# A change to a kernel

A Trainium2 kernel in raw Bass. Each change is traced through the code before it is run; then its result is given, and at the end why.

## The inputs

From the reference program:

~~~python
D_MODEL = 1024
BATCH = 1
SEQ = 512
DEPTH = 2
N_MIXERS = 2
N_RET = (DEPTH + 1) // 2
N_S5 = DEPTH // 2
RET_HEADS = 4
RET_DK = D_MODEL // RET_HEADS
RET_DV = 2 * RET_DK
RET_QK = RET_HEADS * RET_DK
RET_V = RET_HEADS * RET_DV
RET_PROJ = 2 * RET_QK + 2 * RET_V
RET_CHUNK = 128
ROPE_BASE = 10000.0
S5_GROUP = 16
S5_GROUPS = D_MODEL // S5_GROUP
S5_STATE = 64
DT_MIN = 1e-3
DT_MAX = 1e-1
D_FF = 2816
CONV_W = 3
EPS = 1e-6
GRID_W = 64
CTX_LEN = 256
N_FOURIER_GROUPS = 4
FOURIER_GROUP_DIM = D_MODEL // 8
FOURIER_WIDTH = N_FOURIER_GROUPS * FOURIER_GROUP_DIM
N_SGU_HEADS = 4
SGU_HEAD_DIM = D_MODEL // 8
SGU_WIDTH = N_SGU_HEADS * SGU_HEAD_DIM
CHUNK = 128
EVEN_IN_WIDTH = FOURIER_WIDTH + 2 * SGU_WIDTH
EVEN_OUT_WIDTH = FOURIER_WIDTH + SGU_WIDTH
NA_HEADS = 16
NA_HEAD_DIM = D_MODEL // NA_HEADS
WIN_H = 8
WIN_W = 16
N_MOD = 6
NEG_INF = -1e30
N_EVEN = (DEPTH + 1) // 2
N_ODD = DEPTH // 2
_drawn_inputs = setup_inputs
def setup_inputs(seed=0):
    out = dict(first_inputs(seed))
    for name, value in second_inputs(seed + 1).items():
        if name != "x":
            out[name + "_2"] = value
    return out
def setup_inputs(seed=0):
    import zlib
    import numpy as np
    out = dict(_drawn_inputs(seed))
    spreads = {}
    factors = {'s5_lam_re': 8.0,
     's5_c_im': 2.816,
     'ffn_conv_b': 5.138,
     'even_b_s_2': 3.402,
     'odd_q_g_2': 8.0,
     'odd_k_g_2': 8.0,
     'odd_rpb_2': 8.0,
     'ffn_conv_b_2': 8.0}
    for name, (base, spread) in spreads.items():
        noise = np.random.default_rng([zlib.crc32(name.encode()), seed]).standard_normal(out[name].shape)
        drawn = base * np.exp(spread * noise) if base else spread * noise
        out[name] = __import__('jax').numpy.asarray(drawn.astype(out[name].dtype))
    for name, factor in factors.items():
        out[name] = (out[name] * factor).astype(out[name].dtype)
    return out
~~~

## The kernel

This version passes the check below. Parts that the changes do not touch are left out, as marked.

~~~python
import math
from contextlib import ExitStack
import numpy as np
import concourse.bass as bass
from concourse import mybir
F = mybir.dt.float32
R = mybir.dt.float32r
I32 = mybir.dt.int32
ALU = mybir.AluOpType
ACT = mybir.ActivationFunctionType
AX = mybir.AxisListType.X
P = 128
L = 512
LC = 256
NF = 22
# ... lines 16 to 33 left out
W_FFN = {0: 64, 1: 154, 2: 240, 3: 338}
W_S5, W_GLU = 130, 138
W_EVEN, W_EVENV, W_EVENO = 220, 228, 232
W_Q, W_K, W_V, W_O = 306, 314, 322, 330
def w_ret(h):
    return 0 if h == 0 else 12 + 16 * (h - 1)
# ... lines 40 to 46 left out
        self.at = {}
# ... lines 48 to 51 left out
    def up(self, *names):
        self.n += self.step
        for name in names:
            assert self.known or name not in self.at, name
            assert not self.known or self.at[name] == self.n, name
            self.at[name] = self.n
        return self.h, self.step
    def mark(self, name):
        self.at[name] = self.n
    def of(self, name):
        if not self.known:
            return self.h, self.at.get(name, 0)
        return self.h, self.at[name]
# ... lines 65 to 67 left out
    def then_inc(self, h, k):
        return self
class Engine:
# ... lines 71 to 73 left out
    def wait_ge(self, h, v):
        if v > self.waited.get(id(h), 0):
            self.waited[id(h)] = v
            if self.e is not None:
                self.e.wait_ge(h, v)
    def matmul(self, *a, **k):
        return Nothing() if self.e is None else self.e.matmul(*a, **k)
    def transpose(self, *a, **k):
        return Nothing() if self.e is None else self.e.transpose(*a, **k)
    def activation(self, *a, **k):
        return Nothing() if self.e is None else self.e.activation(*a, **k)
    def tensor_tensor(self, *a, **k):
        return Nothing() if self.e is None else self.e.tensor_tensor(*a, **k)
# ... lines 87 to 92 left out
    def scalar_tensor_tensor(self, *a, **k):
        return Nothing() if self.e is None else self.e.scalar_tensor_tensor(*a, **k)
# ... lines 95 to 98 left out
    def reciprocal(self, *a, **k):
        return Nothing() if self.e is None else self.e.reciprocal(*a, **k)
# ... lines 101 to 104 left out
class Space:
    pass
def build(nc, d):
    top = ExitStack()
    with top:
# ... lines 110 to 113 left out
        vec, act, pool, pe = (Done(sem(f"{n}_done")) for n in ("vec", "act", "pool", "pe"))
# ... lines 115 to 118 left out
        BK = [top.enter_context(nc.psum_tensor(f"bk{i}", [P, 512], F)) for i in range(8)]
        B0 = (nc.sbuf_base + 511) // 512 * 512
        END = nc.sbuf_usable_end
        def at(name, off, shape, dt=F):
            size = 4
            for n in shape[1:]:
                size *= n
            assert B0 + off + size <= END, (name, B0 + off + size - END)
            return nc.alloc_sbuf_tensor_at(name, list(shape), dt, offset=B0 + off)
        NR, NH, NA = 4, 3, 2
# ... lines 129 to 134 stand in the diff
        MODREG = 90624
        ar = [at(f"ar{i}", MODREG + 4096 * i, [P, 1024]) for i in range(NA)]
# ... lines 137 to 142 left out
        tm = [at(f"tm{i}", 122880 + 2048 * i, [P, L]) for i in range(2)]
        pr = [at(f"pr{i}", 126976 + 2048 * i, [P, L]) for i in range(2)]
        ssq = at("ssq", 131072, [P, L])
        rs = at("rs", 133120, [P, L])
        CS = 135168
        ctm = [at(f"ctm{i}", CS + 1024 * i, [P, LC]) for i in range(2)]
        cpr = [at(f"cpr{i}", CS + 2048 + 1024 * i, [P, LC]) for i in range(2)]
        cssq = at("cssq", CS + 4096, [P, LC])
        crs = at("crs", CS + 5120, [P, LC])
        Z = 141312
        def vec_of(name, i=0, n=1):
            return pv[:, PV[name] + i:PV[name] + i + n]
        def con(name):
            w = {"invf": 1, "eps": 1}.get(name, 128)
            return cst[:, CC[name]:CC[name] + w]
        def mod(ms, part, j):
            return mods[:, ms, 8 * part + j:8 * part + j + 1]
# ... lines 160 to 177 left out
        bank = [None] * 8
# ... lines 179 to 182 left out
        def gemm(e, tag, w0, n_out, nk, xh, xl, xw, t, banks, frees, pair=False):
# ... lines 184 to 229 left out
        def gemm_tok(e, tag, w0, n_tt, xh, xl, xw, banks, frees):
            u0 = open_units(tag, w0, 4)
            for q in range(4):
                u = u0 + q
                e.wait_ge(*act.of(("hi", u)))
                e.wait_ge(*vec.of(("lo", u)))
                order = [(k, tt) for k in range(2) for tt in range(n_tt)] if q < 3 else \
                        [(k, tt) for tt in range(n_tt) for k in range(2)]
                for k, tt in order:
                    kk = 2 * q + k
                    if kk == 0:
                        claim(e, banks[tt])
                    xw(e, kk)
                    b = BK[banks[tt]][:, :]
                    c = slice(k * 512, k * 512 + 512)
                    h, lo = wh[u % NH][:, c], wl[u % NH][:, c]
                    e.matmul(b, xh(kk, tt), h, start=(kk == 0), stop=False)
                    e.matmul(b, xl(kk, tt), h, start=False, stop=False)
                    mm = e.matmul(b, xh(kk, tt), lo, start=False, stop=(kk == 7))
                    names = []
                    if (k, tt) == order[-1]:
                        names.append(("unit", u))
                    if kk == 7:
                        names.append((tag, tt))
                        bank[banks[tt]] = frees(tt)
                    if names:
                        mm.then_inc(*pe.up(*names))
                yield q
        def run(g):
            for _ in g:
                pass
# ... lines 261 to 290 left out
        def mod_step(e):
# ... lines 292 to 303 left out
            for q, (ms, c) in enumerate(sets):
# ... lines 305 to 308 left out
                last = e.tensor_tensor_reduce(ttr[:, :], ar[n % NA][:, :], cB[c][:, :], 1.0, 0.0, ALU.mult, ALU.add, mods[:, ms, f:f + 1])
                last.then_inc(*vec.up(("ttr", n, len(sets) - 1 - q)))
            feed.append(("a", n))
            if f % 8 == 7:
                part = f // 8
                for ms, c in sets:
# ... lines 315 to 317 left out
                    add = e.tensor_tensor(dst, dst, vec_of(f"adab{layer}", 8 * part, 8), ALU.add)
                    if part in (1, 4):
# ... lines 320 to 323 left out
                        else:
                            gain = vec_of(("n1g" if part == 1 else "n2g") + str(layer - 2), 0, 8)
                            add = e.scalar_tensor_tensor(out=dst, in0=dst, scalar=1.0, in1=gain, op0=ALU.add, op1=ALU.mult)
                    add.then_inc(*vec.up(("mod", ms, part)))
        def need_mod(e, ms, part):
            layer = {0: 0, 1: 1, 2: 2, 4: 2, 3: 3, 5: 3}[ms]
# ... lines 330 to 341 stand in the diff
            if j == 0:
                for other, before in n.war:
                    e.wait_ge(*other.of(before))
            elif n.direct:
                if j > 1:
                    e.wait_ge(*pe.of(("ss", n.tag, j - 2)))
            elif j > 2:
                e.wait_ge(*pool.of(("ss", n.tag, j - 2)))
            e.activation(dst[:, :n.t], n.src[:, j, :n.t], ACT.Square).then_inc(*act.up(("sq", n.tag, j)))
        def norm_add(e, n, j):
            e.wait_ge(*act.of(("sq", n.tag, j)))
            e.wait_ge(*pool.now())
            e.tensor_tensor(n.ssq[:, :n.t], n.ssq[:, :n.t], n.tm[j % 2][:, :n.t], ALU.add).then_inc(*pool.up(("ss", n.tag, j)))
# ... lines 355 to 386 stand in the diff
            e.wait_ge(*vec.of(("mod", n.ms, n.parts[0])))
            if n.columns:
                if j >= 2:
                    e.wait_ge(*vec.of(("h", n.tag, j - 2)))
                e.activation(n.pr[j % 2][:, :].rearrange("p (b r c) -> p b r c", b=4, c=16),
                             n.tm[j % 2][:, :].rearrange("p (r b c) -> p b r c", b=4, c=16),
                             ACT.Identity, bias=mod(n.ms, n.parts[0], j), scale=1.0).then_inc(*act.up(("pm", n.tag, j)))
                e.wait_ge(*act.now())
                e.activation(n.hh[:, j, :], n.pr[j % 2][:, :], ACT.Copy).then_inc(*act.up(("hh", n.tag, j)))
                return
            e.activation(n.hh[:, j, :n.t], n.tm[j % 2][:, :n.t], ACT.Identity, bias=mod(n.ms, n.parts[0], j), scale=1.0).then_inc(*act.up(("hh", n.tag, j)))
        def norm_low(e, n, j):
            e.wait_ge(*act.of(("hh", n.tag, j)))
            if n.columns:
                e.tensor_tensor(n.hl[:, j, :], n.pr[j % 2][:, :], n.hh[:, j, :].bitcast(F), ALU.subtract).then_inc(*vec.up(("h", n.tag, j)))
                return
            e.scalar_tensor_tensor(out=n.hl[:, j, :n.t], in0=n.tm[j % 2][:, :n.t], scalar=mod(n.ms, n.parts[0], j), in1=n.hh[:, j, :n.t].bitcast(F),
                                   op0=ALU.add, op1=ALU.subtract).then_inc(*vec.up(("h", n.tag, j)))
# ... lines 405 to 413 left out
        def norm_act(e, n, b):
            norm_root(e, n, b)
            for j in range(8):
                norm_high(e, n, j)
        def norm_step_vec(e, n, i):
            if i == 0:
# ... lines 420 to 435 stand in the diff
            e.wait_ge(*pe.of((tag, m)))
            e.wait_ge(*vec.of(("mod", ms, part)))
            e.scalar_tensor_tensor(out=x[:, m, :t], in0=BK[b][:, :t], scalar=mod(ms, part, m), in1=x[:, m, :t],
# ... lines 439 to 466 left out
        def end(done, stage):
# ... lines 468 to 473 left out
        r.vv = at("vv", Z + 20480, [P, 4, L])
        r.sg = at("sg", Z + 28672, [P, 4, L])
        r.St = at("St", Z + 36864, [P, 4, L])
        r.O = at("O", Z + 45056, [P, 4, L])
# ... lines 478 to 481 left out
        r.k = at("k", Z + 57344, [P, L])
# ... lines 483 to 494 stand in the diff
                    if w == 0 and behind_q:
# ... lines 496 to 503 stand in the diff
                for mt in range(4):
# ... lines 505 to 512 left out
                for j in range(4):
                    claim(e, j)
                    e.wait_ge(*act.of(("vv", h, 3)))
                    for mt in range(4):
                        e.wait_ge(*vec.of(("st", h, mt)))
                        mm = e.matmul(BK[j][:, mt * 128:L], r.vv[:, mt, j * 128:j * 128 + 128], r.St[:, mt, :L - 128 * mt],
# ... lines 519 to 521 left out
            def mean(h):
                claim(e, 4)
                if h < 3:
                    e.wait_ge(*pool.of(("osum", h, 3)))
                    e.matmul(BK[4][:, :], con("one512"), ssq[:, :], start=True, stop=True).then_inc(*pe.up(("mean", h)))
                else:
                    for j in range(4):
                        e.wait_ge(*act.of(("O", h, j)))
                        mm = e.matmul(BK[4][:, :], con("one512"), r.O[:, j, :], start=(j == 0), stop=(j == 3))
                    mm.then_inc(*pe.up(("mean", h)))
# ... lines 532 to 561 stand in the diff
                if m == 1:
# ... lines 563 to 568 stand in the diff
            for j in range(8):
                norm_square(e, n_r, j, d_x[j // 4], "x")
# ... lines 571 to 578 left out
            def vv(h):
# ... lines 580 to 605 left out
            def squares(h):
                for j in range(4):
                    e.wait_ge(*vec.of(("oc", h, j)))
                    if h < 3 and j == 0:
                        e.wait_ge(*pe.of(("mean", h)))
                        e.activation(ssq[:, :], r.O[:, 0, :], ACT.Square).then_inc(*act.up(("osq", h, 0)))
# ... lines 612 to 614 left out
                    if h == 3 and j >= 2:
                        e.wait_ge(*pe.of(("var3", j - 2)))
# ... lines 617 to 623 stand in the diff
                    if h:
                        e.wait_ge(*pe.of((("out", h - 1), 7)))
                    e.activation(r.oh[:, j, :], r.O[:, j, :], ACT.Copy).then_inc(*act.up(("oh", h, j)))
# ... lines 627 to 655 left out
        def ret_vec(e):
# ... lines 657 to 682 left out
            def decayed(h):
                e.wait_ge(*d_dec.of("decay"))
                for mt in range(4):
# ... lines 686 to 689 left out
                    e.tensor_tensor(r.St[:, mt, :n], BK[4 + mt % 2][:, :n], r.D[:, h, :n], ALU.mult).then_inc(*vec.up(("st", h, mt)))
            def centred(h):
                e.wait_ge(*pe.of(("mean", h)))
# ... lines 693 to 705 stand in the diff
                    e.wait_ge(*act.of(("oh", h, j)))
                    e.tensor_tensor(r.ol[:, j, :], r.O[:, j, :], r.oh[:, j, :].bitcast(F), ALU.subtract).then_inc(*vec.up(("ol", h, j)))
# ... lines 708 to 712 left out
            def project(h):
                lo(e, last_unit(("qk", h, 0), 1, 8) + 2)
                rotate(h, 0)
                if h:
                    centred(h - 1)
# ... lines 718 to 723 stand in the diff
            def gate(h):
                for m in range(4):
# ... lines 726 to 736 left out
            for m in range(2):
                lo(e, last_unit(("out", 2), m, 4) + 2)
                add_to(e, ("out", 2), m, m % 4, X, L, 0, 2)
            centred(3)
            for m in range(2, 6):
                lo(e, last_unit(("out", 2), m, 4) + 2)
                add_to(e, ("out", 2), m, m % 4, X, L, 0, 2)
# ... lines 744 to 749 stand in the diff
        def ret_pool(e):
            e.dma_start(r.posi[:, :], d["pos"].partition_broadcast(P)).then_inc(*d_pos.up("pos"))
# ... lines 752 to 754 left out
            for h in range(3):
                e.wait_ge(*pe.of(("var", h - 1) if h else ("ms", "r")))
                for j in range(1, 4):
                    e.wait_ge(*act.of(("O", h, j)))
                    e.wait_ge(*pool.now())
                    e.tensor_tensor(ssq[:, :], r.O[:, 0, :] if j == 1 else ssq[:, :], r.O[:, j, :], ALU.add).then_inc(*pool.up(("osum", h, j)))
# ... lines 761 to 767 left out
        def ffn(tag, li, ms, x, t, hn, gh, gl, causal, nxt, prev, own=None):
# ... lines 769 to 774 left out
        def ffn_pe(e, f, beside=lambda e, *key: None):
            w0 = W_FFN[f.li]
            for bi, (j0, n) in enumerate(f.blocks):
                for j in range(j0, j0 + n):
                    beside(e, "up", j)
                    b0 = 2 * (j % 2)
                    run(gemm(e, (f.tag, "up", j), w0 + 3 * j0 + 2 * (j - j0), 2, 8, lambda k: f.hn.hh[:, k, :f.t], lambda k: f.hn.hl[:, k, :f.t],
                             h_of(f.hn), f.t, [b0, b0 + 1],
                             lambda m: (vec, ("pr", f.tag, j)) if m else (vec, ("conv", f.tag, j)), pair=(j == 0)))
                for m in gemm(e, (f.tag, "dn", bi), w0 + 3 * j0 + 2 * n, 8, n, lambda k: f.gh[:, k, :], lambda k: f.gl[:, k, :],
                              lambda e, k: e.wait_ge(*vec.of(("gl", f.tag, j0 + k))), f.t, [0, 1, 2, 3],
                              lambda m: (vec, ("x", (f.tag, "dn", bi), m))):
                    beside(e, "dn", bi, m)
            end(pe, f.tag)
        def ffn_act(e, f, beside=lambda e, *key: None):
# ... lines 790 to 817 left out
        def ffn_vec(e, f, beside=lambda e, *key: None):
# ... lines 819 to 840 left out
                    e.tensor_tensor(p[:, :t], g[:, :t], BK[b + 1][:, :t], ALU.mult).then_inc(*vec.up(("pr", f.tag, j)))
# ... lines 842 to 848 left out
        E_d = nc.dram_tensor("E_d", (8, P, 1024), F, kind="Internal").ap()
        F_d = nc.dram_tensor("F_d", (P, 8, 1024), F, kind="Internal").ap()
        K_d = nc.dram_tensor("K_d", (16, 64, 240), F, kind="Internal").ap()
        M_d = nc.dram_tensor("M_d", (P, 64, 128), F, kind="Internal").ap()
# ... lines 853 to 869 left out
        s.tt = at("tt", T0 + 25088, [P, 32, 32])
# ... lines 871 to 1078 left out
        n_s5 = norm("s5", X, L, HH, HL, 1, (0, 1), [])
        n_f1 = norm("f1", X, L, HH, HL, 1, (3, 4), [])
        s.uS = [tm[0], tm[1], pr[0], pr[1]]
        def y_banks(qr):
# ... lines 1083 to 1088 stand in the diff
                    claim(e, 4 + ri)
                for bt in (2 * qr, 2 * qr + 1):
# ... lines 1091 to 1093 left out
                    for ri in range(2):
                        for q in range(4):
                            for hf in range(2):
                                c0 = ri * 512 + q * 128 + 64 * hf
                                o = (4 * (bt % 2) + q) * 64
                                mm = e.matmul(BK[4 + ri][64 * hf:64 * hf + 64, o:o + 64], s.EB[sl][:, c0:c0 + 64],
# ... lines 1100 to 1103 left out
            def own(qr):
                for b in y_banks(qr):
                    claim(e, b)
                for i, bt in enumerate((2 * qr, 2 * qr + 1)):
                    sl = SLOT["M", bt]
                    e.wait_ge(*d_eb[sl].of(("M", bt)))
                    for gg in range(8):
                        o = (4 * i + gg // 2) * 64
                        mm = e.matmul(BK[y_banks(qr)[gg % 2]][:, o:o + 64], s.EB[sl][:, gg * 128:gg * 128 + 128], s.Ux[:, 8 * bt + gg, :],
                                      start=(i == 0 and gg < 2), stop=False)
                    mm.then_inc(*pe.up(("M", bt)))
            def out(qr):
                for i, bt in enumerate((2 * qr, 2 * qr + 1)):
# ... lines 1117 to 1119 left out
                    for q in range(4):
                        for ri, zz in ((0, s.zr), (1, s.zi)):
                            for hf in range(2):
                                rows = slice(64 * hf, 64 * hf + 64)
                                o = (4 * i + q) * 64
                                mm = e.matmul(BK[y_banks(qr)[hf]][:, o + 1:o + 64], s.EB[sl][rows, (4 * ri + q) * 128:(4 * ri + q) * 128 + 128],
# ... lines 1126 to 1220 left out
        def s5_vec(e):
# ... lines 1222 to 1267 left out
            for m in range(8):
# ... lines 1269 to 1275 left out
                xs = X[:, m, :].rearrange("p (c s) -> p s c", s=8)
                e.tensor_tensor(xs, xs, g[:, :].rearrange("p (s c) -> p s c", s=8), ALU.add).then_inc(*vec.up(("x", "glu", m)))
            end(vec, "s5")
        def s5_pool(e):
            fence(e, "ffn0")
            for n, (kind, bt) in enumerate(LOADS):
# ... lines 1282 to 1284 left out
                if kind == "E":
                    for ri in range(2):
                        e.wait_ge(*d_e[ri].of(("e", 7, ri)))
                    src = E_d[bt]
                elif kind == "M":
                    e.wait_ge(*d_m.of(("m", 7)))
                    src = M_d[:, 8 * bt:8 * bt + 8, :].rearrange("p g n -> p (g n)")
                else:
                    e.wait_ge(*d_f.of(("f", 7)))
                    src = F_d[:, bt, :]
                e.dma_start(s.EB[sl][:, :], src).then_inc(*d_eb[sl].up((kind, bt)))
            for m in range(8):
                e.wait_ge(*d_y[m // 2].of(("y", m // 2)))
                e.dma_start(s.Yf[:, m, :].rearrange("p (s c) -> p s c", s=8), Y_d[m].rearrange("(s x) (g c) -> (x g) s c", s=8, c=64)).then_inc(*d_yf[m].up(("yf", m)))
            for j in range(1, 7):
# ... lines 1300 to 1311 stand in the diff
        wsT = at("wsT", Z + 65536, [P, 4, 128])
        bsr = at("bsr", Z + 67584, [1, 4, 128])
        dc = at("dc", Z + 69632, [P, 256])
        vs = at("vs", Z + 70656, [P, 8, 4])
# ... lines 1316 to 1326 stand in the diff
            v.tag, v.x, v.t, v.ms, v.hn, v.nxt, v.nt = tag, x, t, ms, hn, nxt, t // 128
            k = 2 if t == L else 1
            v.fT = at(f"fT{tag}", Z, [P, 4, t])
            v.U = at(f"U{tag}", Z + 4096 * k, [P, 4, t])
            v.Vn = at(f"Vn{tag}", Z + 24576, [P, v.nt, 512])
            v.Ac = at(f"Ac{tag}", Z + 24576 + 4096 * k, [P, 2, v.nt, 256])
            v.dl = at(f"dl{tag}", Z + (40960 if t == L else 32768), [P, 2, v.nt, t])
# ... lines 1334 to 1343 stand in the diff
                    claim(e, b)
                    e.wait_ge(*act.of(("fu", tag, g)))
# ... lines 1346 to 1348 left out
            def over_l(g):
# ... lines 1350 to 1352 left out
                for tt in range(nt):
                    e.wait_ge(*act.of(("ac", tag, g, tt)))
                    for w in range(2):
                        n += 1
                        mm = e.matmul(BK[g][:, :t], v.Ac[:, g % 2, tt, w * 128:w * 128 + 128], v.dl[:, w, tt, :], start=(n == 1), stop=(n == 2 * nt))
# ... lines 1358 to 1369 left out
            for g in range(4):
                b = 4 + g % 2
                claim(e, b)
                for ch in range(nt):
                    e.wait_ge(*vec.of(("vv", tag, ch)))
                    e.matmul(BK[b][:, ch * 128:ch * 128 + 128], v.Vn[:, ch, g * 128:g * 128 + 128], wsT[:, g, :], start=True, stop=False)
                    mm = e.matmul(BK[b][:, ch * 128:ch * 128 + 128], con("ones")[0:1, :], bsr[0:1, g, :], start=False, stop=True)
# ... lines 1377 to 1382 left out
        def even_act(e, v, prev, early=lambda e, m: None, beside=lambda e, m: None):
# ... lines 1384 to 1428 left out
        def even_vec(e, v, early=lambda e, m: None, beside=lambda e, m: None):
# ... lines 1430 to 1476 left out
        o.O = [at(f"O{n}", Z + 65536 + 2048 * n, [P, 4, 128]) for n in range(2)]
# ... lines 1478 to 1480 left out
        o.st = at("st", MODREG + 22528, [P, 8, 4])
        o.Bh = [tm[n] for n in range(2)]
        o.ot = [at(f"ot{n}", CS + 2048 * n, [P, 512]) for n in range(2)]
        VAR = [(0, 256, 128), (256, 384, 0), (640, 256, 0)]
# ... lines 1485 to 1494 left out
        def odd_pe(e):
            def blk(key, m, t):
                i = NUM[key] + m
                b = 4 + i % 2
                claim(e, b)
# ... lines 1500 to 1512 stand in the diff
                             lambda k, tt: CL[:, k, tt * 128:tt * 128 + 128], h_of(n_co), [2 * hb, 2 * hb + 1], lambda tt: (act, ("vc", hb, tt))))
            heads("k", W_K, L, n_o)
            for hb in range(2):
                run(gemm_tok(e, ("vt", hb), W_V + 4 * hb, 4, lambda k, tt: HH[:, k, tt * 128:tt * 128 + 128],
# ... lines 1517 to 1557 left out
            def turn(m):
                claim(e, 7)
                e.wait_ge(*vec.of(("ov", 8 * m + 7)))
                for qb in range(4):
                    mm = e.transpose(BK[7][:, qb * 128:qb * 128 + 128], o.O[m % 2][:, qb, :], con("ident"))
# ... lines 1563 to 1577 left out
        def odd_act(e):
            def root(key, m, t):
# ... lines 1580 to 1582 left out
            def heads(key, t, hn, beside=None):
                for m in range(8):
                    i = NUM[key] + m
                    hi(e, last_unit(key, m, 8) + 2)
                    e.wait_ge(*pe.of((key, m)))
                    if i >= 2:
                        e.wait_ge(*vec.of(("qk",) + QK_AT[i - 2]))
                    else:
                        e.wait_ge(*vec.of(("h", "o", 7)))
                    e.activation(pr[i % 2][:, :t], BK[m % 4][:, :t], ACT.Square).then_inc(*act.up(("qs", key, m)))
# ... lines 1593 to 1602 stand in the diff
            for hb in range(2):
                for q in range(4):
# ... lines 1605 to 1649 left out
        def odd_vec(e):
            def finish(key, m, t, dst, gain):
# ... lines 1652 to 1654 left out
                e.reciprocal(s_, s_).then_inc(*vec.up())
                e.wait_ge(*vec.now())
                e.scalar_tensor_tensor(out=dst[:, m, :], in0=BK[m % 4][:, :t], scalar=vec_of(gain), in1=s_, op0=ALU.mult, op1=ALU.mult).then_inc(*vec.up(("qk", key, m)))
            def heads(key, t, dst, gain, beside=None):
                for m in range(8):
                    lo(e, last_unit(key, m, 8) + 2)
# ... lines 1661 to 1670 stand in the diff
                for q in range(4):
                    lo(e, base[("vc", hb)] + q + 2)
            heads("k", L, o.K, "kg")
# ... lines 1674 to 1689 left out
            for i in range(NI + 3):
                if i < NI:
                    h, qb, kts, nl = item(i)
                    var = VAR[0 if qb == 0 else (2 if qb == 3 else 1)][0]
# ... lines 1694 to 1745 left out
        def bias(e, h):
# ... lines 1747 to 1754 left out
        ghC, glC = at("ghC", Z, [P, 8, LC], R), at("glC", Z + 24576, [P, 8, LC], R)
        f0 = ffn("f0", 0, 0, X, L, n_f0, ghX, glX, True, n_s5, "ret")
        f1 = ffn("f1", 1, 1, X, L, n_f1, ghX, glX, True, n_fin, "s5")
        f2 = ffn("f2", 2, 2, X, L, n_f2, ghX, glE, False, n_o, "ce")
# ... lines 1759 to 1786 stand in the diff
            ret_act(e)
            tables_act(e, 0)
            norm_act(e, n_f0, 5)
# ... lines 1790 to 1803 left out
            def context(e, m):
                if m == 0:
                    for j in range(8):
                        norm_square(e, n_ce, j, d_cx, "cx")
# ... lines 1808 to 1816 stand in the diff
        def vector_program(e):
            ret_vec(e)
            norm_vec(e, n_f0)
# ... lines 1820 to 1823 left out
            end(vec, "ffn0")
            s5_vec(e)
            norm_vec(e, n_f1)
            ffn_vec(e, f1)
# ... lines 1828 to 1836 stand in the diff
        def gpsimd_program(e):
            ret_pool(e)
# ... lines 1839 to 1845 left out
            e.dma_start(v_x.dl[:, :, :, :], d["dft512"]).then_inc(*d_dl["e"].up("dft"))
# ... lines 1847 to 1986 left out
    pair = lambda v: v.reshape(32, 128).T
    conv = lambda w: np.concatenate([_cols(w[k].reshape(-1)) for k in range(3)], axis=1)
    parts = {
        "adab0": _cols(i["ada_b"][0]), "adab1": _cols(i["ada_b"][1]), "adab2": _cols(i["ada_b_2"][0]), "adab3": _cols(i["ada_b_2"][1]),
        "n1g0": _cols(i["norm1_g_2"][0]), "n1g1": _cols(i["norm1_g_2"][1]),
        "n2g0": _cols(i["norm2_g_2"][0]), "n2g1": _cols(i["norm2_g_2"][1]), "fng": _cols(i["final_norm_g"]),
        "cw0": conv(i["ffn_conv_w"][0]), "cw1": conv(i["ffn_conv_w"][1]), "cw2": conv(i["ffn_conv_w_2"][0]), "cw3": conv(i["ffn_conv_w_2"][1]),
        "cb0": _cols(i["ffn_conv_b"][0]), "cb1": _cols(i["ffn_conv_b"][1]), "cb2": _cols(i["ffn_conv_b_2"][0]), "cb3": _cols(i["ffn_conv_b_2"][1]),
# ... lines 1995 to 2017 left out
    st = np.clip(qc - 8, 0, 48)
# ... lines 2019 to 2041 left out
    pr = lambda w: w.reshape(32, 128, 16).transpose(1, 0, 2)
# ... lines 2043 to 2064 left out
~~~

## The check

Each version is built for the chip and then run in the instruction-level simulator with its race detector on. The run must end, and the outputs must be finite and agree with the reference within bounds. A version can fail by a data race, a semaphore race, a deadlock, NaN or inf, wrong values, a read of memory that it has not written, or a refusal by the build. The simulator fills memory that was never written with NaN and refuses most reads of bytes that still belong to an earlier tile.

## Change 1, to the kernel above

~~~diff
--- before.py
+++ after.py
@@ -129,6 +129,7 @@
         X = at("X", 0, [P, 8, L])
         HH = at("HH", 16384, [P, 8, L], R)
         HL = at("HL", 32768, [P, 8, L], R)
+        nst = at("nst", 49152, [P, 128])
         raw = [at(f"raw{i}", 49664 + 4096 * i, [P, 1024]) for i in range(NR)]
         wh = [at(f"wh{i}", 66048 + 4096 * i, [P, 1024], R) for i in range(NH)]
         wl = [at(f"wl{i}", 78336 + 4096 * i, [P, 1024], R) for i in range(NH)]
@@ -330,12 +331,27 @@
             while mm_.n <= layer * 48 + 8 * part + 7:
                 mod_step(e)
             e.wait_ge(*vec.of(("mod", ms, part)))
-        def norm(tag, src, t, hh, hl, ms, parts, war, direct=False, columns=False):
+        st_ = Space()
+        st_.n = 0
+        def norm(tag, src, t, hh, hl, ms, parts, war, direct=False, columns=False, b=5):
             n = Space()
             n.direct, n.columns = direct, columns
+            n.b = b
             n.tag, n.src, n.t, n.hh, n.hl, n.ms, n.parts, n.war = tag, src, t, hh, hl, ms, parts, war
-            n.tm, n.pr, n.ssq, n.rs = (tm, pr, ssq, rs) if t == L else (ctm, cpr, cssq, crs)
+            n.tm, n.pr, n.ssq = (tm, pr, ssq) if t == L else (ctm, cpr, cssq)
+            n.nt = t // 128
+            n.st = nst[:, st_.n:st_.n + n.nt]
+            st_.n += n.nt
             return n
+        def token_sums(e, b, src, w, start, stop):
+            for tt in range(src.shape[1] // 128):
+                mm = e.matmul(BK[b][:, tt:tt + 1], src[:, tt * 128:tt * 128 + 128], w, start=(start and tt == 0),
+                              stop=(stop and tt == src.shape[1] // 128 - 1))
+            return mm
+        def spread(e, b, col, n):
+            for tt in range(n):
+                mm = e.transpose(BK[b][:, tt * 128:tt * 128 + 128], col[:, tt:tt + 1].to_broadcast([P, 128]), con("ident"))
+            return mm
         def norm_square(e, n, j, done, name):
             e.wait_ge(*done.of(name))
             dst = n.ssq if j == 0 and not n.direct else n.tm[j % 2]
@@ -355,32 +371,36 @@
         def norm_sum(e, n, b):
             claim(e, b)
             bank[b] = (act, ("root", n.tag))
+            w = con("one1024")[:, 0:1]
             if n.direct:
                 for j in range(8):
                     e.wait_ge(*act.of(("sq", n.tag, j)))
-                    e.matmul(BK[b][:, :n.t], con("one1024"), n.tm[j % 2][:, :n.t], start=(j == 0),
-                             stop=(j == 7)).then_inc(*pe.up(("ss", n.tag, j), *([("ms", n.tag)] if j == 7 else [])))
+                    mm = token_sums(e, b, n.tm[j % 2][:, :n.t], w, j == 0, j == 7)
+                    mm.then_inc(*pe.up(("ss", n.tag, j), *([("ms", n.tag)] if j == 7 else [])))
                 return
             e.wait_ge(*pool.of(("ss", n.tag, 6)))
-            e.matmul(BK[b][:, :n.t], con("one1024"), n.ssq[:, :n.t], start=True, stop=False)
+            token_sums(e, b, n.ssq[:, :n.t], w, True, False)
             e.wait_ge(*act.of(("sq", n.tag, 7)))
-            e.matmul(BK[b][:, :n.t], con("one1024"), n.tm[1][:, :n.t], start=False, stop=True).then_inc(*pe.up(("ms", n.tag)))
+            token_sums(e, b, n.tm[1][:, :n.t], w, False, True).then_inc(*pe.up(("ms", n.tag)))
+        def norm_turn(e, n, b, last=None):
+            e.wait_ge(*vec.of(("rs", n.tag)))
+            spread(e, b, n.st, n.nt).then_inc(*pe.up(("turned", n.tag)))
+            assert n.b == b
+            bank[b] = (vec, last or ("xs", n.tag, 7))
         def norm_root(e, n, b):
             e.wait_ge(*d_cst.of("cst"))
             e.wait_ge(*pe.of(("ms", n.tag)))
-            for other, before in n.war:
-                e.wait_ge(*other.of(before))
-            e.activation(n.rs[:, :n.t], BK[b][:, :n.t], ACT.Sqrt, bias=con("eps"), scale=1.0).then_inc(*act.up(("root", n.tag)))
+            e.activation(n.st, BK[b][:, :n.nt], ACT.Sqrt, bias=con("eps"), scale=1.0).then_inc(*act.up(("root", n.tag)))
         def norm_inverse(e, n):
             e.wait_ge(*act.of(("root", n.tag)))
-            e.reciprocal(n.rs[:, :n.t], n.rs[:, :n.t]).then_inc(*vec.up(("rs", n.tag)))
+            e.reciprocal(n.st, n.st).then_inc(*vec.up(("rs", n.tag)))
         def norm_scaled(e, n, j):
-            e.wait_ge(*vec.of(("rs", n.tag)))
+            e.wait_ge(*pe.of(("turned", n.tag)))
             e.wait_ge(*vec.of(("mod", n.ms, n.parts[1])))
             if j >= 2:
                 e.wait_ge(*act.of(("hh", n.tag, j - 2)))
                 e.wait_ge(*vec.of(("h", n.tag, j - 2)))
-            e.scalar_tensor_tensor(out=n.tm[j % 2][:, :n.t], in0=n.src[:, j, :n.t], scalar=mod(n.ms, n.parts[1], j), in1=n.rs[:, :n.t],
+            e.scalar_tensor_tensor(out=n.tm[j % 2][:, :n.t], in0=n.src[:, j, :n.t], scalar=mod(n.ms, n.parts[1], j), in1=BK[n.b][:, :n.t],
                                    op0=ALU.mult, op1=ALU.mult).then_inc(*vec.up(("xs", n.tag, j)))
         def norm_high(e, n, j):
             e.wait_ge(*vec.of(("xs", n.tag, j)))
@@ -420,16 +440,16 @@
                 need_mod(e, n.ms, n.parts[0])
                 need_mod(e, n.ms, n.parts[1])
                 norm_inverse(e, n)
-                norm_scaled(e, n, 0)
                 return
-            if i < 8:
-                norm_scaled(e, n, i)
-            norm_low(e, n, i - 1)
+            if i < 9:
+                norm_scaled(e, n, i - 1)
+            if i > 1:
+                norm_low(e, n, i - 2)
         def norm_step_act(e, n, b, i):
             if i == 0:
                 norm_root(e, n, b)
-            else:
-                norm_high(e, n, i - 1)
+            elif i > 1:
+                norm_high(e, n, i - 2)
         def h_of(n):
             return lambda e, k: e.wait_ge(*vec.of(("h", n.tag, k)))
         def add_to(e, tag, m, b, x, t, ms, part):
@@ -483,12 +503,15 @@
         d_dec, d_pos = landing("decay"), landing("pos")
         n_r = norm("r", X, L, HH, HL, 0, (0, 1), [])
         n_f0 = norm("f0", X, L, HH, HL, 0, (3, 4), [(pe, ("var", 2)), (vec, ("ol", 3, 3)), (vec, ("rot", 3, 1)), (pe, ("var", 3))])
+        def ret_st(h):
+            return nst[:, 64 + 4 * h:68 + 4 * h]
         def ret_pe(e):
             norm_sum(e, n_r, 5)
+            norm_turn(e, n_r, 5)
             xw = h_of(n_r)
             hh = lambda k: HH[:, k, :]
             hl = lambda k: HL[:, k, :]
-            def qkv(h, behind_q=None, behind_k=None):
+            def qkv(h, behind_q=None, behind_k=None, behind_v=None):
                 for w in range(2):
                     run(gemm(e, ("qk", h, w), w_ret(h) + 2 * w, 2, 8, hh, hl, xw, L, [2 * w, 2 * w + 1],
                              lambda m: (vec, ("rotb", h, w)), pair=(h == 0 and w == 0)))
@@ -496,8 +519,10 @@
                         behind_q()
                     if w == 1 and behind_k:
                         behind_k()
-                run(gemm_tok(e, ("v", h), w_ret(h) + 4, 4, lambda k, tt: HH[:, k, tt * 128:tt * 128 + 128],
-                             lambda k, tt: HL[:, k, tt * 128:tt * 128 + 128], xw, [0, 1, 2, 3], lambda tt: (act, ("vv", h, tt))))
+                for q in gemm_tok(e, ("v", h), w_ret(h) + 4, 4, lambda k, tt: HH[:, k, tt * 128:tt * 128 + 128],
+                                  lambda k, tt: HL[:, k, tt * 128:tt * 128 + 128], xw, [0, 1, 2, 3], lambda tt: (act, ("vv", h, tt))):
+                    if q == 0 and behind_v:
+                        behind_v()
             def gate(h):
                 run(gemm(e, ("g", h), w_ret(h) + 8, 4, 8, hh, hl, xw, L, [0, 1, 2, 3], lambda m: (act, ("sg", h, m))))
             def attend(h):
@@ -532,30 +557,34 @@
                 bank[4] = (vec, ("oc", h, 3))
             def var(h):
                 claim(e, 5)
+                w = con("one512")[:, 0:1]
                 if h < 3:
                     e.wait_ge(*pool.of(("vsum", h, 3)))
-                    e.matmul(BK[5][:, :], con("one512"), ssq[:, :], start=True, stop=True).then_inc(*pe.up(("var", h)))
+                    token_sums(e, 5, ssq, w, True, True).then_inc(*pe.up(("var", h)))
                 else:
                     for j in range(4):
                         e.wait_ge(*act.of(("osq", h, j)))
-                        e.matmul(BK[5][:, :], con("one512"), pr[j % 2][:, :], start=(j == 0),
-                                 stop=(j == 3)).then_inc(*pe.up(("var3", j), *([("var", h)] if j == 3 else [])))
+                        token_sums(e, 5, pr[j % 2], w, j == 0, j == 3).then_inc(*pe.up(("var3", j), *([("var", h)] if j == 3 else [])))
                 bank[5] = (act, ("oroot", h))
+            def turned(h):
+                e.wait_ge(*vec.of(("ors", h)))
+                spread(e, 5, ret_st(h), 4).then_inc(*pe.up(("oturned", h)))
+                bank[5] = (vec, ("on", h, 3))
             def out(h):
                 return gemm(e, ("out", h), w_ret_out(h), 8, 4, lambda k: r.oh[:, k, :], lambda k: r.ol[:, k, :],
                             lambda e, k: e.wait_ge(*vec.of(("ol", h, k))), L, [0, 1, 2, 3], lambda m: (vec, ("x", ("out", h), m)))
             qkv(0)
             gate(0)
             attend(0)
-            qkv(1, lambda: mean(0), lambda: var(0))
+            qkv(1, lambda: mean(0), lambda: var(0), lambda: turned(0))
             run(out(0))
             gate(1)
             attend(1)
-            qkv(2, lambda: mean(1), lambda: var(1))
+            qkv(2, lambda: mean(1), lambda: var(1), lambda: turned(1))
             run(out(1))
             gate(2)
             attend(2)
-            qkv(3, lambda: mean(2), lambda: var(2))
+            qkv(3, lambda: mean(2), lambda: var(2), lambda: turned(2))
             gate(3)
             attend(3)
             for m in out(2):
@@ -563,6 +592,7 @@
                     mean(3)
                 if m == 5:
                     var(3)
+            turned(3)
             run(out(3))
             end(pe, "ret")
         def ret_act(e):
@@ -617,7 +647,7 @@
                     e.activation(pr[j % 2][:, :], r.O[:, j, :], ACT.Square).then_inc(*act.up(("osq", h, j)))
             def root(h):
                 e.wait_ge(*pe.of(("var", h)))
-                e.activation(rs[:, :], BK[5][:, :], ACT.Sqrt, bias=con("eps"), scale=1.0).then_inc(*act.up(("oroot", h)))
+                e.activation(ret_st(h), BK[5][:, 0:4], ACT.Sqrt, bias=con("eps"), scale=1.0).then_inc(*act.up(("oroot", h)))
             def high(h, u):
                 for j in range(4):
                     e.wait_ge(*vec.of(("og", h, j)))
@@ -693,13 +723,14 @@
                 e.wait_ge(*act.of(("O", h, 3)))
                 for j in range(4):
                     e.tensor_tensor(r.O[:, j, :], r.O[:, j, :], BK[4][:, :], ALU.subtract).then_inc(*vec.up(("oc", h, j)))
+            def inverse(h):
+                e.wait_ge(*act.of(("oroot", h)))
+                e.reciprocal(ret_st(h), ret_st(h)).then_inc(*vec.up(("ors", h)))
             def gated(h, u):
-                e.wait_ge(*act.of(("oroot", h)))
-                e.reciprocal(rs[:, :], rs[:, :]).then_inc(*vec.up(("ors", h)))
+                e.wait_ge(*pe.of(("oturned", h)))
                 for j in range(4):
-                    e.wait_ge(*vec.of(("ors", h)))
                     e.wait_ge(*act.of(("osq", h, j)))
-                    e.tensor_tensor(r.O[:, j, :], r.O[:, j, :], rs[:, :], ALU.mult).then_inc(*vec.up())
+                    e.tensor_tensor(r.O[:, j, :], r.O[:, j, :], BK[5][:, :], ALU.mult).then_inc(*vec.up(("on", h, j)))
                     e.wait_ge(*vec.now())
                     e.wait_ge(*act.of(("sg", h, j)))
                     e.tensor_tensor(r.O[:, j, :], r.O[:, j, :], r.sg[:, j, :], ALU.mult).then_inc(*vec.up(("og", h, j)))
@@ -718,6 +749,7 @@
                 lo(e, last_unit(("qk", h, 1), 1, 8) + 2)
                 rotate(h, 1)
                 if h:
+                    inverse(h - 1)
                     gated(h - 1, base[("v", h)] + 2)
                 for q in range(4):
                     lo(e, base[("v", h)] + q + 2)
@@ -744,6 +776,8 @@
             for m in range(6, 8):
                 lo(e, last_unit(("out", 2), m, 4) + 2)
                 add_to(e, ("out", 2), m, m % 4, X, L, 0, 2)
+                if m == 6:
+                    inverse(3)
             gated(3, base[("out", 3)])
             out(3)
             end(vec, "ret")
@@ -1083,6 +1117,7 @@
             return (2, 3) if qr % 2 == 0 else (6, 7)
         def s5_pe(e):
             norm_sum(e, n_s5, 5)
+            norm_turn(e, n_s5, 5)
             g = gemm(e, "s5u", W_S5, 8, 8, lambda k: HH[:, k, :], lambda k: HL[:, k, :], h_of(n_s5), L, [0, 1], lambda m: (act, ("u", m)), pair=True)
             def past(qr):
                 for ri in range(2):
@@ -1300,12 +1335,12 @@
                 norm_add(e, n_f1, j)
             end(pool, "s5")
         n_fin = norm("fin", X, L, None, None, None, None, [])
-        n_e = norm("e", X, L, HH, HL, 2, (0, 1), [], direct=True)
+        n_e = norm("e", X, L, HH, HL, 2, (0, 1), [], direct=True, b=4)
         def fin_vec(e):
             norm_inverse(e, n_fin)
             for j in range(8):
-                e.wait_ge(*vec.of(("rs", "fin")))
-                e.scalar_tensor_tensor(out=X[:, j, :], in0=X[:, j, :], scalar=vec_of("fng", j), in1=rs[:, :], op0=ALU.mult, op1=ALU.mult).then_inc(*vec.up(("x", "fin", j)))
+                e.wait_ge(*pe.of(("turned", "fin")))
+                e.scalar_tensor_tensor(out=X[:, j, :], in0=X[:, j, :], scalar=vec_of("fng", j), in1=BK[n_fin.b][:, :], op0=ALU.mult, op1=ALU.mult).then_inc(*vec.up(("x", "fin", j)))
         CX = at("CX", Z + 16384, [P, 8, LC])
         CH = at("CH", Z + 49152, [P, 8, LC], R)
         CL = at("CL", Z + 57344, [P, 8, LC], R)
@@ -1316,11 +1351,11 @@
         d_cx, d_ev = landing("cx"), landing("even")
         d_dl = {"e": landing("dft"), "ce": landing("dft")}
         mk = at("mk", 126976, [P, 896])
-        n_f2 = norm("f2", X, L, HH, HL, 2, (3, 4), [])
-        n_ce = norm("ce", CX, LC, CH, CL, 4, (0, 1), [(vec, ("end", "s5"))])
-        n_cf2 = norm("cf2", CX, LC, CH, CL, 4, (3, 4), [])
+        n_f2 = norm("f2", X, L, HH, HL, 2, (3, 4), [], b=6)
+        n_ce = norm("ce", CX, LC, CH, CL, 4, (0, 1), [(vec, ("end", "s5"))], b=4)
+        n_cf2 = norm("cf2", CX, LC, CH, CL, 4, (3, 4), [], b=4)
         n_o = norm("o", X, L, HH, HL, 3, (0, 1), [], columns=True)
-        n_co = norm("co", CX, LC, CH, CL, 5, (0, 1), [])
+        n_co = norm("co", CX, LC, CH, CL, 5, (0, 1), [], b=6)
         n_f3 = norm("f3", X, L, HH, HL, 3, (3, 4), [])
         def even(tag, x, t, ms, hn, nxt):
             v = Space()
@@ -1334,10 +1369,11 @@
             return v
         v_x = even("e", X, L, 2, n_e, n_f2)
         v_c = even("ce", CX, LC, 4, n_ce, n_cf2)
-        def even_pe(e, v, beside=lambda e, m: None):
+        def even_pe(e, v, early=lambda e, m: None, beside=lambda e, m: None):
             tag, t, nt, hn = v.tag, v.t, v.nt, v.hn
-            run(gemm(e, (tag, "in"), W_EVEN, 8, 8, lambda k: hn.hh[:, k, :t], lambda k: hn.hl[:, k, :t], h_of(hn), t, [0, 1, 2, 3],
-                     lambda m: (act, ("fu", tag, m)), pair=True))
+            for m in gemm(e, (tag, "in"), W_EVEN, 8, 8, lambda k: hn.hh[:, k, :t], lambda k: hn.hl[:, k, :t], h_of(hn), t, [0, 1, 2, 3],
+                          lambda m: (act, ("fu", tag, m)), pair=True):
+                early(e, m)
             def over_c(g):
                 for tt in range(nt):
                     b = 4 + tt % 2
@@ -1500,13 +1536,14 @@
                 e.wait_ge(*act.of(("qs", key, m)))
                 e.matmul(BK[b][:, :t], con("blk64"), pr[i % 2][:, :t], start=True, stop=True).then_inc(*pe.up(("qb", key, m)))
                 bank[b] = (act, ("qr", key, m))
-            def heads(key, w0, t, hn):
+            def heads(key, w0, t, hn, beside=lambda m: None):
                 for m in gemm(e, key, w0, 8, 8, lambda k: hn.hh[:, k, :t], lambda k: hn.hl[:, k, :t], h_of(hn), t, [0, 1, 2, 3],
                               lambda m: (vec, ("qk", key, m)), pair=(key == "q")):
                     for i in ((0, 1) if key == "q" and m == 2 else (m - 1,) if m else ()):
                         blk(key, i, t)
+                    beside(m)
                 blk(key, 7, t)
-            heads("q", W_Q, L, n_o)
+            heads("q", W_Q, L, n_o, lambda m: norm_turn(e, n_co, 6) if m == 2 else None)
             heads("kc", W_K, LC, n_co)
             for hb in range(2):
                 run(gemm_tok(e, ("vc", hb), W_V + 4 * hb, 2, lambda k, tt: CH[:, k, tt * 128:tt * 128 + 128],
@@ -1593,10 +1630,9 @@
                     if m:
                         root(key, m - 1, t)
                     if beside is not None:
-                        norm_step_act(e, beside, 5, m)
+                        for i in EARLY.get(m, ()):
+                            norm_step_act(e, beside, 6, i)
                 root(key, 7, t)
-                if beside is not None:
-                    norm_step_act(e, beside, 5, 8)
             fence(e, "cf2")
             heads("q", L, n_o, n_co)
             heads("kc", LC, n_co)
@@ -1661,10 +1697,9 @@
                     if m:
                         finish(key, m - 1, t, dst, gain)
                     if beside is not None:
-                        norm_step_vec(e, beside, m)
+                        for i in EARLY.get(m, ()):
+                            norm_step_vec(e, beside, i)
                 finish(key, 7, t, dst, gain)
-                if beside is not None:
-                    norm_step_vec(e, beside, 8)
             heads("q", L, o.Q, "qg", n_co)
             heads("kc", LC, o.Kc, "kg")
             for hb in range(2):
@@ -1759,28 +1794,44 @@
         fc = ffn("cf2", 2, 4, CX, LC, n_cf2, ghC, glC, False, n_co, "f2")
         f3 = ffn("f3", 3, 3, X, L, n_f3, ghX, glX, False, None, "odd")
         PIECES = {("up", 6): 0, ("dn", 0, 0): 1, ("dn", 0, 4): 2, ("up", 8): 3, ("up", 10): 4, ("up", 12): 5, ("up", 14): 6, ("dn", 1, 2): 7}
-        CONTEXT = {3: (0,), 4: (1, 2), 5: (3, 4), 6: (5, 6), 7: (7, 8)}
+        CONTEXT = {3: (0,), 5: (1, 2, 3), 6: (4, 5, 6), 7: (7, 8, 9)}
+        EARLY = {0: (0,), 3: (1,), 4: (2, 3), 5: (4, 5), 6: (6, 7), 7: (8, 9)}
+        BESIDE = {0: (0,), 2: (1,), 3: (2,), 4: (3,), 5: (4,), 6: (5,), 7: (6,), 8: (7,), 9: (8,), 10: (9,)}
+        def steps_act(n):
+            return lambda e, *key: [norm_step_act(e, n, n.b, i) for i in BESIDE.get(key[1], ())] if key[0] == "up" else None
+        def steps_vec(n):
+            return lambda e, *key: [norm_step_vec(e, n, i) for i in BESIDE.get(key[1], ())] if key[0] == "up" else None
         def tensor_program(e):
             e.wait_ge(*d_cst.of("cst"))
             ret_pe(e)
             norm_sum(e, n_f0, 5)
+            norm_turn(e, n_f0, 5)
             ffn_pe(e, f0, lambda e, *key: piece_pe(e, PIECES[key]) if key in PIECES else None)
             end(pe, "ffn0")
             s5_pe(e)
             norm_sum(e, n_f1, 5)
+            norm_turn(e, n_f1, 5)
             ffn_pe(e, f1)
             norm_sum(e, n_fin, 5)
+            norm_turn(e, n_fin, 5, ("x", "fin", 7))
             norm_sum(e, n_e, 4)
-            even_pe(e, v_x, lambda e, m: norm_sum(e, n_ce, 4) if m == 2 else None)
-            norm_sum(e, n_f2, 5)
-            even_pe(e, v_c)
+            norm_turn(e, n_e, 4)
+            def context(e, m):
+                if m == 2:
+                    norm_sum(e, n_ce, 4)
+                if m == 4:
+                    norm_turn(e, n_ce, 4)
+            even_pe(e, v_x, beside=context)
+            norm_sum(e, n_f2, 6)
+            even_pe(e, v_c, early=lambda e, m: norm_turn(e, n_f2, 6) if m == 2 else None)
             norm_sum(e, n_cf2, 4)
-            ffn_pe(e, f2)
+            ffn_pe(e, f2, lambda e, *key: norm_turn(e, n_cf2, 4) if key == ("up", 2) else None)
             norm_sum(e, n_o, 5)
-            ffn_pe(e, fc)
-            norm_sum(e, n_co, 5)
+            ffn_pe(e, fc, lambda e, *key: norm_turn(e, n_o, 5) if key == ("up", 2) else None)
+            norm_sum(e, n_co, 6)
             odd_pe(e)
             norm_sum(e, n_f3, 5)
+            norm_turn(e, n_f3, 5)
             ffn_pe(e, f3)
         def scalar_program(e):
             e.wait_ge(*d_pv.of("pv"))
@@ -1808,9 +1859,9 @@
                 for i in CONTEXT.get(m, ()):
                     norm_step_act(e, n_ce, 4, i)
             even_act(e, v_x, "f1", beside=context)
-            even_act(e, v_c, "e", lambda e, m: [norm_step_act(e, n_f2, 5, i) for i in ((m, 8) if m == 7 else (m,))])
-            ffn_act(e, f2, lambda e, *key: norm_step_act(e, n_cf2, 4, key[1]) if key[0] == "up" and key[1] <= 8 else None)
-            ffn_act(e, fc, lambda e, *key: norm_step_act(e, n_o, 5, key[1]) if key[0] == "up" and key[1] <= 8 else None)
+            even_act(e, v_c, "e", lambda e, m: [norm_step_act(e, n_f2, 6, i) for i in EARLY.get(m, ())])
+            ffn_act(e, f2, steps_act(n_cf2))
+            ffn_act(e, fc, steps_act(n_o))
             odd_act(e)
             norm_act(e, n_f3, 5)
             ffn_act(e, f3)
@@ -1828,9 +1879,9 @@
             fin_vec(e)
             norm_vec(e, n_e)
             even_vec(e, v_x, beside=lambda e, m: [norm_step_vec(e, n_ce, i) for i in CONTEXT.get(m, ())])
-            even_vec(e, v_c, lambda e, m: [norm_step_vec(e, n_f2, i) for i in ((m, 8) if m == 7 else (m,))])
-            ffn_vec(e, f2, lambda e, *key: norm_step_vec(e, n_cf2, key[1]) if key[0] == "up" and key[1] <= 8 else None)
-            ffn_vec(e, fc, lambda e, *key: norm_step_vec(e, n_o, key[1]) if key[0] == "up" and key[1] <= 8 else None)
+            even_vec(e, v_c, lambda e, m: [norm_step_vec(e, n_f2, i) for i in EARLY.get(m, ())])
+            ffn_vec(e, f2, steps_vec(n_cf2))
+            ffn_vec(e, fc, steps_vec(n_o))
             odd_vec(e)
             norm_vec(e, n_f3)
             ffn_vec(e, f3)
~~~

### Trace

Step 1. The hunks, in order.
- `nst`, [P,128] F at 49152.
- `norm` gains `b` and a private `n.st`; new `token_sums` and `spread`.
- `norm_sum` writes `nt` PSUM columns; new `norm_turn`; root and reciprocal run on `n.st`; `norm_scaled` reads `BK[n.b]`.
- `norm_step_*` take ten steps, 0..9.
- Retention: `ret_st`, `turned`, `inverse`, and `("on",h,j)` on bank 5.
- `norm_turn` added in `s5_pe`; `fin_vec` reads PSUM.
- Banks: e, ce, cf2 use 4; f2, co use 6; the rest 5.
- `even_pe` gains `early`; odd `heads` gains `beside`.
- Schedules `CONTEXT`, `EARLY`, `BESIDE`, and the engine programs.

Step 2. Space. `HL` ends at 32768 + 8·512·4 = 49152. `nst` takes 512 bytes, to 49664, where `raw0` begins. Columns: nine norms of t=512 (r, f0, s5, f1, fin, e, f2, o, f3) take 36, and ce, cf2, co take 6, so 42 in all. `ret_st(3)` is 76..79. Nothing overlaps `nst` among the printed allocations. Lines 137 to 142 are left out.

Step 3. Arithmetic of `token_sums`. The stationary operand is `src[:, 128 tokens]`, the moving one a [P,1] column of ones/1024, so the output is [token,1] in column tt. Only tt=0 of the first call has start. Does that spoil columns 1..3? The Trainium skill's PSUM page says `first_mm` clears the bits of the whole bank in the written quadrants, and a later matmul without it overwrites where the bit is clear. So columns 1..3 overwrite on the first round and add on later ones. The start comes before any of them in issue order, and matmuls complete in program order. For f0, `ssq` starts and `tm[1]` adds; for e, j=0..7 add. The values are right.

Step 4. `spread`. Input [P,128] is column tt repeated; its transpose puts st[token] at out[i, token] for every i. Four fp32 transposes fill 512 columns, or two fill 256. A later transpose may clear bits but not data, and the old `turn` packs one bank the same way. Operands are SBUF F, the output F in PSUM. `scalar_tensor_tensor` and `tensor_tensor` then have one PSUM tensor input (`BK[n.b]`, `BK[5]`), within VectorE's limit.

Step 5. Removed waits. `norm_root` loses the war list, which guarded `rs`; `n.st` is private, and `norm_square` at j=0 still waits on war before writing `ssq`. `norm_scaled(0)` writes `tm[0]`, which the sum read: it waits turned, which follows rs, then root, then ms on PE. That covers it.

Step 6. Does anything take a bank between a sum and its turn, since `norm_turn` makes no claim?
- r, f0, s5, f1, fin, e, f3: the turn follows at once.
- ce: bank 4, sum at m=2 and turn at m=4 of the `beside` loop. That gemm's banks are left out; its reader uses the same four-bank pattern elsewhere, but this stays unseen.
- f2: bank 6, turned in the input gemm, whose banks are [0,1,2,3].
- cf2 on 4, o on 5: turned before up 2; up banks are `b0, b0+1` within 0..3.
- co: bank 6; `blk` claims `4 + i % 2`, only 4 and 5. The choice of 6 keeps clear of them here, and act passes 6 too.
Afterwards `bank[b]` is `("xs",tag,7)`, or `("x","fin",7)`, the last reader.

Step 7. Step indices. Vec: i=1 gives scaled(0); i=2 scaled(1), low(0); i=8 scaled(7), low(6); i=9 low(7). Act: i=2 high(0), i=9 high(7). `EARLY`, `CONTEXT` and `BESIDE` each list 0..9 once. scaled(2) at i=3 waits hh 0 from act i=2, and low(1) at i=3 waits hh 1 from act i=3, which waits xs 1 from vec i=2. No cycle. `norm_act` still runs eight highs; the full `norm_vec` is left out.

Step 8. Deadlock in the deferred turns. co: vec runs step 0 at m=0, needing root from act at m=0, needing (q,0) and ms. PE turns after m=2; blk 0 and 1 before it need only the squares. Vec scaled(0) is at m=3. At m=4 act does root(3) before its highs, so vec's finish(3) is served before low(0). For cf2 and o: inverse at vec up 0, turn before PE up 2, scaled(0) at vec up 2. For ce: inverse at m=3, turn at m=4, scaled at 5. For f2: inverse at m=0, turn at m=2, scaled at 3. Each turn depends only on earlier trips.

Step 9. Could the pair form skip m=2? `(0, 1) if key == "q" and m == 2` shows that m=2 is yielded under pair.

Step 10. Retention h=0..2. PE: var(h) after w=1, v trip q=0, then turned(h). Trip 0 needs unit base v; vec has done `lo(last_unit(("qk",h,1),1,8) + 2)`, which reaches base v + 1, and rotate frees banks 0..3 before `inverse`. So PE reaches turned without needing `gated`. `inverse` waits oroot, which waits var, already issued. Act's exact placing of `root` is left out, though the old `gated` already waited for it before converting later v units.

Step 11. Retention h=3. var(3) follows m=5 and turned(3) follows m=7. Vec runs `inverse(3)` after add 6, having converted beyond m=7's need with +2 (two m per unit at nk=4). PE m=7 claims bank 3, freed at x 3. Then turned, `gated(3)`, out(3). No circle in the printed lines. bank[5] becomes `("on",3,3)`, which f0's claim waits for.

Step 12. `gated` races. The wait on `("oturned",h)` orders the bank 5 read after PE; `("osq",h,j)` keeps act's read of O ahead of the in-place write; `vec.now()` separates the two multiplies. PE rewrites bank 5 only past `claim`. `ret_st` is written by act, inverted after oroot, read by PE after ors.

Step 13. Names. `EARLY` is set in `build` before the programs run; `n.b == b` holds at every printed call; `("turned",tag)` and `("on",h,j)` are each raised once.

Step 14. No fault found. The riskiest new access is the vector read of `BK[n.b]` for co while the q heads cycle banks 4 and 5; `b=6` with `bank[b] = (vec, last or ("xs", n.tag, 7))` closes it. What remains is in unseen lines: the even output gemm's banks and act's root order. The forecast is a pass.

Verdict before the run: it passes the check (chance of passing: 80 in 100).

### Result

The version passed the check. It also gave the right result on a Trainium2 chip.

## Why change 1 passed

A near version deadlocked:

~~~text
DeadlockException: Deadlock detected!
simulate(): machine quiescent with 48 timeline(s) still parked — deadlock:
  core 0 I-15966: parked on SemWait { wait: SyncWait { sync_type: semaphore, id: 103, ant_name: Some("pe_done_4"), wait_mode: sem_ge_imm, wait_value: Some(133), wait_reg: None }, receive_overhead_ns: 7 }
  core 0 I-1938: parked on SemWait { wait: SyncWait { sync_type: semaphore, id: 100, ant_name: Some("vec_done_1"), wait_mode: sem_ge_imm, wait_value: Some(290), wait_reg: None }, receive_overhead_ns: 29 }
[cut]
~~~

From that version to this one:

~~~diff
--- before.py
+++ after.py
@@ -593,6 +593,5 @@
                 if m == 5:
                     var(3)
-                if m == 6:
-                    turned(3)
+            turned(3)
             run(out(3))
             end(pe, "ret")
@@ -725,7 +724,8 @@
                 for j in range(4):
                     e.tensor_tensor(r.O[:, j, :], r.O[:, j, :], BK[4][:, :], ALU.subtract).then_inc(*vec.up(("oc", h, j)))
-            def gated(h, u):
+            def inverse(h):
                 e.wait_ge(*act.of(("oroot", h)))
                 e.reciprocal(ret_st(h), ret_st(h)).then_inc(*vec.up(("ors", h)))
+            def gated(h, u):
                 e.wait_ge(*pe.of(("oturned", h)))
                 for j in range(4):
@@ -750,4 +750,5 @@
                 rotate(h, 1)
                 if h:
+                    inverse(h - 1)
                     gated(h - 1, base[("v", h)] + 2)
                 for q in range(4):
@@ -776,4 +777,6 @@
                 lo(e, last_unit(("out", 2), m, 4) + 2)
                 add_to(e, ("out", 2), m, m % 4, X, L, 0, 2)
+                if m == 6:
+                    inverse(3)
             gated(3, base[("out", 3)])
             out(3)
~~~

The easiest place to break is the last retention head, where PE's `turned(3)` needs vector work while vector work needs PE.

`turned` waits on `vec.of(("ors", h))`. In the near version it ran at `m == 6` inside `for m in out(2)`, ahead of the m=7 matmuls. The reciprocal raising `("ors", 3)` sat at the head of `gated(3, ...)`, after all the vector adds. The add for m=7 waits on `pe.of((tag, m))`, whose matmuls stood behind `turned(3)`. Each engine issues its stream in order, so neither could advance.

The message fits: waits on `pe_done_4` for 133 and `vec_done_1` for 290 are both parked. That these are this pair is likely, since the message names only the counters and its list is cut.

Here `turned(3)` follows the whole loop, so the m=7 product is issued first. That move alone breaks the printed circle (not run alone). `inverse(3)` after the m=6 add also raises `("ors", 3)` before the vector engine waits for m=7. `gated` then waits for `("oturned", 3)`, with the reciprocal already behind it.

The rule comes from the code's waits and the message: a wait must not stand ahead, in its own stream, of work that its producer needs.

The trace in hindsight. The forecast was right. Step 11 decided it: `turned(3)` follows m=7 and `inverse(3)` follows add 6. Step 14 ranked the co bank as riskiest instead.

Step 12 is false: "PE rewrites bank 5 only past `claim`". `turned` makes no claim; its `("ors", h)` wait, which follows `oroot`'s read of the bank, protects that rewrite. Step 8 says that blk 0 and 1 "need only the squares" and does not name the `claim(e, b)` that `blk` also runs.

Steps 2, 6, 7 and 10 touch left-out lines: the layout, the even output gemm's banks, `norm_vec` and act's order around `root`. The pass settles these doubts for the simulated run; the separate chip run gave the right result.

To carry over. When a PE step that waits on a vector result is put inside a gemm loop, check that the vector engine produces that result before it waits for any product PE issues after that step.
